# A change to a kernel

A Trainium2 kernel in raw Bass. Each change is traced through the code before it is run; then its result is given, and at the end why.

## The inputs

From the reference program:

~~~python
D_MODEL = 1024
BATCH = 1
SEQ = 1024
DEPTH = 2
H_DN = 4
DK_DN = 128
DV_DN = 128
DN_CONV = 4
DN_CHUNK = 64
H_FOX = 4
D_FOX = 128
D_DIFF = 64
H_DIFF = D_MODEL // (2 * D_DIFF)
ROPE_THETA = 10000.0
Q_BLOCK = 128
D_FF = 128 * ((8 * D_MODEL // 3 + 127) // 128)
FFN_CONV = 3
EPS = 1e-6
N_EVEN = (DEPTH + 1) // 2
N_ODD = DEPTH // 2
DN_QKV = H_DN * (2 * DK_DN + DV_DN)
EV_SIZES = (DN_QKV, H_DN * DV_DN, H_DN, H_DN, H_FOX * D_FOX, H_FOX * D_FOX, H_FOX * D_FOX, H_FOX)
EV_IN = DN_QKV + H_DN * DV_DN + 2 * H_DN + 3 * H_FOX * D_FOX + H_FOX
OD_IN = 3 * D_MODEL
kernel_name = 'hybrid_deltanet_fox_diffattn_convffn'
_drawn_inputs = setup_inputs
def setup_inputs(seed: int = 0) -> dict:
    key = jax.random.key(seed)
    ks = jax.random.split(key, 20)
    f32 = jnp.float32
    nrm = lambda kk, shape, scale: jax.random.normal(kk, shape, f32) * scale
    dt = jnp.exp(jax.random.uniform(ks[5], (N_EVEN, H_DN), f32, math.log(1e-3), math.log(1e-1)))
    return {
        'x': nrm(ks[0], (BATCH, SEQ, D_MODEL), 1.0),
        'ev_norm_w': 1.0 + nrm(ks[1], (N_EVEN, D_MODEL), 0.02),
        'ev_w_in': nrm(ks[2], (N_EVEN, D_MODEL, EV_IN), D_MODEL ** -0.5),
        'dn_conv_w': nrm(ks[3], (N_EVEN, DN_CONV, DN_QKV), DN_CONV ** -0.5),
        'dn_a_log': jnp.log(jax.random.uniform(ks[4], (N_EVEN, H_DN), f32, 1.0, 16.0)),
        'dn_dt_bias': dt + jnp.log(-jnp.expm1(-dt)),
        'dn_norm_w': 1.0 + nrm(ks[6], (N_EVEN, DV_DN), 0.02),
        'fox_f_bias': 2.0 + nrm(ks[7], (N_EVEN, H_FOX), 0.5),
        'ev_w_out': nrm(ks[8], (N_EVEN, D_MODEL, D_MODEL), D_MODEL ** -0.5),
        'od_norm_w': 1.0 + nrm(ks[9], (N_ODD, D_MODEL), 0.02),
        'od_w_in': nrm(ks[10], (N_ODD, D_MODEL, OD_IN), D_MODEL ** -0.5),
        'diff_lambda': nrm(ks[11], (N_ODD, 4, D_DIFF), 0.1),
        'diff_subln_w': 1.0 + nrm(ks[12], (N_ODD, 2 * D_DIFF), 0.02),
        'od_w_out': nrm(ks[13], (N_ODD, D_MODEL, D_MODEL), D_MODEL ** -0.5),
        'ffn_norm_w': 1.0 + nrm(ks[14], (DEPTH, D_MODEL), 0.02),
        'ffn_w_up': nrm(ks[15], (DEPTH, D_MODEL, 2 * D_FF), D_MODEL ** -0.5),
        'ffn_conv_w': nrm(ks[16], (DEPTH, FFN_CONV, D_FF), FFN_CONV ** -0.5),
        'ffn_conv_b': nrm(ks[17], (DEPTH, D_FF), 0.02),
        'ffn_w_down': nrm(ks[18], (DEPTH, D_FF, D_MODEL), D_FF ** -0.5),
        'final_norm_w': 1.0 + nrm(ks[19], (D_MODEL,), 0.02),
    }
def setup_inputs(seed=0):
    import zlib
    import numpy as np
    out = dict(_drawn_inputs(seed))
    spreads = {}
    factors = {'dn_norm_w': 5.028,
     'od_norm_w': 3.233,
     'diff_subln_w': 6.279,
     'ffn_norm_w': 2.696,
     'ffn_conv_b': 4.001,
     'final_norm_w': 2.837}
    for name, (base, spread) in spreads.items():
        noise = np.random.default_rng([zlib.crc32(name.encode()), seed]).standard_normal(out[name].shape)
        drawn = base * np.exp(spread * noise) if base else spread * noise
        out[name] = __import__('jax').numpy.asarray(drawn.astype(out[name].dtype))
    for name, factor in factors.items():
        out[name] = (out[name] * factor).astype(out[name].dtype)
    return out
~~~

## The kernel

This version passes the check below. Parts that the changes do not touch are left out, as marked.

~~~python
from contextlib import ExitStack
import numpy as np
import concourse.bass as bass
from concourse import mybir
F32, F32R, BF16 = mybir.dt.float32, mybir.dt.float32r, mybir.dt.bfloat16
ALU, ACT, AX = mybir.AluOpType, mybir.ActivationFunctionType, mybir.AxisListType
P = 128
D = 1024
S = 1024
KT = D // P
NT = S // P
HALF = 512
H_DN, H_FOX, H_DIFF = 4, 4, 8
DH = 64
CHUNK = 64
FF = 2816
FT = FF // P
GROUPS = FT // 2
EPS = 1e-6
NEG = -1e30
LAMBDA_INIT = 0.8 - 0.6 * float(np.exp(-0.3))
B_SMALL = 0
B_DN = 1
B_Z = B_DN + 3 * H_DN
B_FOX = B_Z + H_DN
B_EVOUT = B_FOX + 3 * H_FOX
B_FFN0 = B_EVOUT + KT
B_DIFF = B_FFN0 + 3 * FT
B_ODOUT = B_DIFF + 3 * H_DIFF
B_FFN1 = B_ODOUT + KT
N_BLOCKS = B_FFN1 + 3 * FT
RING = 3
assert N_BLOCKS % RING == 0
C_NORM = 0
C_DNCONV = C_NORM + 5 * KT
C_FFN = C_DNCONV + 12 * 4
C_DNW = C_FFN + 2 * FT * 4
C_SUBLN = C_DNW + 1
C_LAM = C_SUBLN + 1
C_ROW = C_LAM + 4 * DH
N_COLS = C_ROW + 3
R_BETA, R_G, R_F, R_TAIL = 0, 32, 64, 96
LEVELS = 6
SHARE = (17, 17, 17, 17, 16, 16, 16, 16, 12)
assert sum(SHARE) == 144
HALVES_DONE = [[j for j in range(6) if sum(SHARE[:n]) < 24 * (j + 1) <= sum(SHARE[:n + 1])] for n in range(9)]
assert all(len(x) < 2 for x in HALVES_DONE)
rounds = lambda tile: 2 + tile + max(0, tile - 4)
class Chain:
    def __init__(self, engine, sem):
        self.engine, self.sem, self.start, self.n = engine, sem, 0, 0
    def __call__(self, instruction):
        instruction.then_inc(self.sem, 1)
        self.n += 1
        self.engine.wait_ge(self.sem, self.start + self.n)
    def enter(self, i, per, first=0):
        self.outer, self.per = self.start + self.n, per
        self.start, self.n = i * per + (self.outer - first * per), 0
    def leave(self, count):
        assert self.n == self.per, f"{self.engine}: {self.n} links in the body, not {self.per}"
        self.start, self.n = self.outer + count * self.per, 0
def build(nc, t, debug=None):
    with ExitStack() as ctx:
        sb = lambda name, shape, dt=F32: ctx.enter_context(nc.sbuf_tensor(name, shape, dt))
        X = sb("X", [P, KT, S])
        HNH = sb("HNH", [P, KT, S], F32R)
        HNL = sb("HNL", [P, KT, S], F32R)
        WRAW = sb("WRAW", [P, RING, D])
        WH = sb("WH", [P, RING, D], F32R)
        WL = sb("WL", [P, RING, D], F32R)
        ident = sb("ident", [P, P])
        ones = sb("ones", [P, P])
        cols = sb("cols", [P, N_COLS])
        epsc = sb("epsc", [P, 1])
# ... lines 75 to 77 left out
        def stage(**shapes):
            with ExitStack() as own:
                return {n: own.enter_context(nc.sbuf_tensor(n, s, d)) for n, (s, d) in shapes.items()}
        even = ExitStack()
        CHL = even.enter_context(nc.sbuf_tensor("CHL", [P, S], F32R))
# ... lines 83 to 86 left out
        dn = stage(
            SC=row, TE=([P, NT, P], F32), TKN=([P, NT, P], F32), GLB=([P, 4, 16], F32), SELG=([P, 4, P], F32),
            LM=([P, LEVELS, P], F32), MI=([P, P], F32), te=([P, P], F32), tkn=([P, P], F32), glt=([P, 4, 2], F32),
# ... lines 90 to 94 left out
        att = dict(
            rawq=row, rawk=row, rawv=row, QH=row_r, QL=row_r, KH=row_r, KL=row_r,
            VH=([P, NT, P], F32R), VL=([P, NT, P], F32R), PTH=([P, NT, P], F32R), PTL=([P, NT, P], F32R),
            e0=([P, 2, S], F32), ot=([P, P], F32), sums=([P, 2, 2], F32), nmax=([P, 2], F32), rinv=([P, 4], F32),
        )
        fox = stage(**{f"f_{k}": v for k, v in att.items()}, SELC=([P, 4, P], F32), selc=([P, P], F32R))
        even.close()
        dif = stage(**{f"d_{k}": v for k, v in att.items()}, e1=row, xs=row, cosT=row, sinT=row,
                    sqd=([P, P], F32), dsc=([P, 8], F32))
        ost = stage(xt=([P, 2, S], F32))
        ffn = stage(
            HH=([P, 4, S], F32R), HL=([P, 4, S], F32R), cv=([P, 2, S], F32), hb=([P, S], F32), fp=([P, 2, 4], F32),
# ... lines 107 to 110 left out
        ps = ctx.enter_context(nc.psum_tensor("ps", [P, 8, HALF], F32))
        bank = lambda b, n=1: ps[:, b:b + n, :].rearrange("p b c -> p (b c)")
        names = (
            "consts_in x_in spilled w_split w_split_hi blocks_freed first_half small_consts "
            "sq_done sq_added sum_ready root_ready hn_scaled hn_hi hn_ready out_scaled out_sent out_w "
            "pe_chain act_chain dve_chain stage_end "
            "conv_start conv_taps dn_silu rows_in rows_y rows_abs rows_l rows_scan rows_turned rows_kept "
            "rows_tail glb_ready te_ready chl_ready "
            "dn_loaded dn_staged dn_turn1 dn_square dn_ss dn_root dn_scale dn_turn2 dn_evac2 dn_pair dn_dec dn_exp dn_mask "
# ... lines 120 to 124 left out
        sem = {n: ctx.enter_context(nc.semaphore(n)) for n in names}
        w_loaded = [ctx.enter_context(nc.semaphore(f"w_loaded{i}")) for i in range(RING)]
        dn_stored = [ctx.enter_context(nc.semaphore(f"dn_stored{i}")) for i in range(2)]
        for kind in "fd":
            for n in ("raw_written swapped_q swapped_k roped qk_hi qk_lo turned turn_hi turn_lo scored max_ready exped "
                      "combined pv_done squared ss_ready rootd o_scaled o_turned o_written sel_ready").split():
                sem[f"{kind}_{n}"] = ctx.enter_context(nc.semaphore(f"{kind}_{n}"))
# ... lines 132 to 136 left out
            def load(b, slot, turn):
                sp.dma_start(WRAW[:, slot, :], t["w"][b, :, :]).then_inc(w_loaded[slot], 16)
# ... lines 139 to 145 left out
        def _(pool):
            def split(b, slot, turn):
                pool.wait_ge(w_loaded[slot], turn * 16 + 16)
                pool.tensor_tensor(WH[:, slot, :], WRAW[:, slot, :], ones[:, 0:1].to_broadcast([P, D]), ALU.mult).then_inc(
                    s["w_split_hi"], 1)
                pool.wait_ge(s["w_split_hi"], b + 1)
                pool.tensor_tensor(WL[:, slot, :], WRAW[:, slot, :], WH[:, slot, :], ALU.subtract).then_inc(
                    s["w_split"], 1)
            pool.wait_ge(s["small_consts"], 1)
            for b in range(RING):
                split(b, b, 0)
            with pool.Fori(1, N_BLOCKS // RING) as i:
                for slot in range(RING):
                    pool.wait_ge(s["blocks_freed"], i * RING + slot - RING + 1)
                    split(i * RING + slot, slot, i)
        def stage_end(eng, n):
            eng.drain().then_inc(s["stage_end"], 1)
            eng.wait_ge(s["stage_end"], 3 * n)
        @block.tensor
        def _(pe):
            def split_product(out, wh, wl, xh, xl, first, last):
                pe.matmul(out, wh, xh, start=first, stop=False)
                pe.matmul(out, wh, xl, start=False, stop=False)
                return pe.matmul(out, wl, xh, start=False, stop=last)
# ... lines 170 to 209 left out
            def turn4(bk, src, name=None):
                for h in range(4):
                    tr = pe.transpose(bank(bk)[:, h * P:h * P + P], src[:, h, :], ident[:, :])
                return tr
# ... lines 214 to 294 left out
            def attention(kind, buf, maps, heads, b0, halves_before):
                z = lambda n: s[f"{kind}_{n}"]
                g = lambda n: buf[f"{kind}_{n}"]
                def proj(hp, m0, m1):
                    for m in range(m0, m1):
                        j, k, p = m // 24, m % 24 // 3, m % 3
                        slot, half = (b0 + j // 2) % RING, j % 2
                        if m % 48 == 0:
                            pe.wait_ge(s["w_split"], 3 * hp + (b0 + j // 2 + 1))
                        if m % 24 == 0 and not (isinstance(hp, int) and hp == 0 and j < 2):
                            pe.wait_ge(z("raw_written"), 6 * hp + (j - 1))
                        cs, ts = slice(k * P, k * P + P), slice(half * HALF, half * HALF + HALF)
                        mm = pe.matmul(bank(half), (WL if p == 2 else WH)[:, slot, cs],
                                       (HNL if p == 1 else HNH)[:, k, ts], start=m % 24 == 0, stop=m % 24 == 23)
                        if m % 24 == 23:
                            mm.then_inc(s["first_half"] if half == 0 else s["blocks_freed"], 1)
# ... lines 311 to 332 left out
                def turn(h, tt, r):
                    done = 14 * h + (rounds(tt) + r)
                    if r == 0:
                        pe.wait_ge(z("combined" if kind == "d" else "exped"), 8 * h + tt + 1)
                    pe.wait_ge(z("turn_lo"), done)
                    for j in range(4 * r, min(4 * r + 4, tt + 1)):
                        tr = pe.transpose(bank(6)[:, (j - 4 * r) * P:(j - 4 * r + 1) * P],
                                          g("e0")[:, tt % 2, j * P:j * P + P], ident[:, :])
                    tr.then_inc(z("turned"), 1)
                def turn_v(h):
                    for r in range(2):
                        if r == 0:
                            pe.wait_ge(z("raw_written"), 6 * h + 6)
                        if r or not (isinstance(h, int) and h == 0):
                            pe.wait_ge(z("turn_lo"), 14 * h + r)
                        for j in range(4):
                            tr = pe.transpose(bank(6)[:, j * P:j * P + P],
                                              g("rawv")[:, (4 * r + j) * P:(4 * r + j + 1) * P], ident[:, :])
                        tr.then_inc(z("turned"), 1)
                def values(h, tt):
                    pe.wait_ge(z("turn_lo"), 14 * h + rounds(tt + 1))
                    if not (isinstance(h, int) and h == 0 and tt == 0):
                        pe.wait_ge(z("o_written"), 8 * h + tt)
                    for j in range(tt + 1):
                        mm = split_product(bank(7)[:, 0:P], g("PTH")[:, j, :], g("PTL")[:, j, :], g("VH")[:, j, :],
                                           g("VL")[:, j, :], j == 0, j == tt)
                    mm.then_inc(z("pv_done"), 1)
                def turn_o(h, tt):
                    pe.wait_ge(z("o_scaled"), 8 * h + tt + 1)
                    pe.transpose(bank(7)[:, 2 * P:3 * P], g("ot")[:, :], ident[:, :]).then_inc(z("o_turned"), 1)
                def head(h, nxt):
                    turn_v(h)
                    if not (isinstance(h, int) and h == 0):
                        turn_o(h - 1, NT - 1)
                    m = 0
                    for tt in range(NT + 1):
                        a, b = (6, SHARE[tt]) if tt < NT else (4, 8)
                        a, b = m + a, m + b
                        if tt < NT:
                            scores(h, tt)
                        if tt:
                            turn(h, tt - 1, 0)
                        if nxt is not None:
                            proj(nxt, m, a)
                        if tt >= 2:
                            turn_o(h, tt - 2)
                        if tt > 4:
                            turn(h, tt - 1, 1)
                        if nxt is not None:
                            proj(nxt, a, b)
                        if tt:
                            values(h, tt - 1)
                        m += SHARE[tt]
                        if nxt is not None:
                            proj(nxt, b, m)
                proj(0, 0, 144)
                head(0, 1)
                with pe.Fori(1, heads - 1) as h:
# ... lines 391 to 393 left out
            def out_projection(b0, first_k):
                for m in range(KT):
                    b = b0 + m
                    if m >= 2:
                        pe.wait_ge(s["out_added"], first_k + m - 1)
                    for half in range(2):
                        pe.wait_ge(s["w_split"], b + 1)
                        for k in range(KT):
                            if m == 0 and half == 0:
                                pe.wait_ge(s["o_split"], first_k + k + 1)
                            cs, ts = slice(k * P, k * P + P), slice(half * HALF, half * HALF + HALF)
                            mm = split_product(bank(2 * (m % 2) + half), WH[:, b % RING, cs], WL[:, b % RING, cs],
                                               HNH[:, k, ts], HNL[:, k, ts], k == 0, k == KT - 1)
                        mm.then_inc(s["first_half"] if half == 0 else s["blocks_freed"], 1)
# ... lines 408 to 459 left out
        def _(act):
# ... lines 461 to 578 left out
            def attention(kind, buf, maps, heads, b0, half0, o_tile, links):
                z = lambda n: s[f"{kind}_{n}"]
                g = lambda n: buf[f"{kind}_{n}"]
                scale = DH ** -0.5 if kind == "d" else 1.0
                def evacuate(hp, j):
                    if j % 2 == 0:
                        act.wait_ge(s["first_half"], 3 * hp + (half0 + j // 2 + 1))
                    else:
                        act.wait_ge(s["blocks_freed"], 3 * hp + (b0 + j // 2 + 1))
                    dst = g(("rawq", "rawk", "rawv")[j // 2])[:, (j % 2) * HALF:(j % 2 + 1) * HALF]
                    act.activation(dst, bank(j % 2), ACT.Copy,
                                   scale=P ** -0.5 if kind == "f" and j < 2 else 1.0).then_inc(z("raw_written"), 1)
                    if kind == "d" and j in (1, 3):
                        if j == 3:
                            act.wait_ge(z("roped"), 2 * hp + 1)
                        act.wait_ge(z("raw_written"), 6 * hp + j + 1)
                        raw = g(("rawq", "rawk")[j // 2])
                        for a, b in ((0, 32), (32, 0), (64, 96), (96, 64)):
                            act.dma_start(buf["xs"][a:a + 32, :], raw[b:b + 32, :]).then_inc(
                                z("swapped_q" if j == 1 else "swapped_k"), 16)
                def qk_high(h, which):
                    name, raw = ("QH", "rawq") if which == 0 else ("KH", "rawk")
                    if which == 0:
                        act.wait_ge(z("raw_written"), 6 * h + 4)
                        if kind == "d":
                            act.wait_ge(z("roped"), 2 * h + 2)
                    act.activation(g(name)[:, :], g(raw)[:, :], ACT.Copy).then_inc(z("qk_hi"), 1)
                def o_root(h, tt):
                    if kind == "d":
                        act.wait_ge(z("pv_done"), 8 * h + tt + 1)
                        act.activation(buf["sqd"][:, :], bank(7)[:, 0:P], ACT.Square,
                                       accum_out=buf["dsc"][:, 0:1]).then_inc(z("squared"), 1)
                        act.wait_ge(z("ss_ready"), 8 * h + tt + 1)
                        link(act.activation(buf["dsc"][:, 2:3], buf["dsc"][:, 1:2], ACT.Ln))
                        act.activation(buf["dsc"][:, 2:3], buf["dsc"][:, 2:3], ACT.Exp, scale=-0.5).then_inc(
                            z("rootd"), 1)
                def o_write(h, tt):
                    act.wait_ge(z("o_turned"), 8 * h + tt + 1)
                    act.activation(X[:, o_tile + h, tt * P:(tt + 1) * P], bank(7)[:, 2 * P:3 * P], ACT.Copy,
                                   scale=small[:, 40:41] if kind == "d" else 1.0).then_inc(z("o_written"), 1)
                def turned_high(h, tt, r):
                    act.wait_ge(z("turned"), 14 * h + (rounds(tt) + r + 1))
                    if r == 0 and tt:
                        act.wait_ge(z("pv_done"), 8 * h + tt)
                    c = min(4, tt + 1 - 4 * r)
                    act.activation(g("PTH")[:, 4 * r:4 * r + c, :],
                                   bank(6)[:, 0:c * P].rearrange("p (j c) -> p j c", j=c), ACT.Copy).then_inc(
                        z("turn_hi"), 1)
                def exponent(h, tt, m):
                    n = P * (tt + 1)
                    if m == 0 and tt >= 2:
                        act.wait_ge(z("turned"), 14 * h + rounds(tt - 1))
                    act.wait_ge(z("max_ready"), (8 * h + tt) * maps + m + 1)
                    act.activation(g("e0")[:, tt % 2, 0:n] if m == 0 else buf["e1"][:, 0:n], bank(2 + 2 * m, 2)[:, 0:n],
                                   ACT.Exp, bias=g("nmax")[:, m:m + 1], scale=scale,
                                   accum_out=g("sums")[:, tt % 2, m:m + 1]).then_inc(z("exped"), 1)
                def head(h, nxt):
                    for r in range(2):
                        act.wait_ge(z("turned"), 14 * h + r + 1)
                        act.activation(g("VH")[:, 4 * r:4 * r + 4, :], bank(6).rearrange("p (j c) -> p j c", j=4),
                                       ACT.Copy).then_inc(z("turn_hi"), 1)
                    if not (isinstance(h, int) and h == 0):
                        o_root(h - 1, NT - 1)
                        o_write(h - 1, NT - 1)
                    act.wait_ge(z("qk_lo"), 2 * h + 2)
                    for tt in range(NT + 1):
                        if tt >= 2:
                            o_root(h, tt - 2)
                        if tt:
                            turned_high(h, tt - 1, 0)
                        if tt < NT:
                            exponent(h, tt, 0)
                        elif nxt is not None:
                            qk_high(nxt, 0)
                        if tt >= 2:
                            o_write(h, tt - 2)
                        if tt > 4:
                            turned_high(h, tt - 1, 1)
                        if tt < NT and maps == 2:
                            exponent(h, tt, 1)
                        if nxt is not None:
                            if tt == NT:
                                qk_high(nxt, 1)
                            for j in HALVES_DONE[tt]:
                                evacuate(nxt, j)
                for j in range(6):
                    evacuate(0, j)
                act.preload_act_table_set(exp_ln)
                qk_high(0, 0)
# ... lines 668 to 676 left out
            def out_projection(x_src, first):
                for k in range(KT):
                    act.activation(HNH[:, k, :], X[:, k, :], ACT.Copy).then_inc(s["o_hi"], 1)
                for m in range(KT):
                    if m >= 2:
                        act.wait_ge(s["out_added"], first + m - 1)
                    act.dma_start(ost["xt"][:, m % 2, :], x_src[m * P:(m + 1) * P, :]).then_inc(s["x_back"], 16)
                    act.wait_ge(s["x_back"], 16 * (first + m + 1))
# ... lines 685 to 729 left out
        def _(dve):
# ... lines 731 to 784 left out
            SC = dn["SC"]
# ... lines 786 to 885 left out
            def attention(kind, buf, maps, heads, links):
                z = lambda n: s[f"{kind}_{n}"]
                g = lambda n: buf[f"{kind}_{n}"]
                def rope(hp, which):
                    raw, name = (g("rawq"), "swapped_q") if which == 0 else (g("rawk"), "swapped_k")
                    dve.wait_ge(z(name), 64 * hp + 64)
                    link(dve.tensor_tensor(buf["xs"][:, :], buf["xs"][:, :], buf["sinT"][:, :], ALU.mult))
                    link(dve.tensor_tensor(raw[:, :], raw[:, :], buf["cosT"][:, :], ALU.mult))
                    dve.tensor_tensor(raw[:, :], raw[:, :], buf["xs"][:, :], ALU.add).then_inc(z("roped"), 1)
                def qk_low(h, which):
                    hi, lo, raw = (("QH", "QL", "rawq"), ("KH", "KL", "rawk"))[which]
                    dve.wait_ge(z("qk_hi"), 2 * h + which + 1)
                    dve.tensor_tensor(g(lo)[:, :], g(raw)[:, :], g(hi)[:, :], ALU.subtract).then_inc(z("qk_lo"), 1)
                def o_sum(h, tt):
                    if kind == "d":
                        dve.wait_ge(z("squared"), 8 * h + tt + 1)
                        ss, x, ri = buf["dsc"][:, 0:1], buf["dsc"][:, 1:2], g("rinv")[:, tt % 4:tt % 4 + 1]
                        link(dve.tensor_scalar(x, ss, ri, ri, ALU.mult, ALU.mult))
                        dve.tensor_scalar(x, x, 1.0 / P, EPS, ALU.mult, ALU.add).then_inc(z("ss_ready"), 1)
                def o_scale(h, tt):
                    ri = g("rinv")[:, tt % 4:tt % 4 + 1]
                    if kind == "d":
                        x, y, w = buf["dsc"][:, 1:2], buf["dsc"][:, 2:3], buf["dsc"][:, 3:4]
                        dve.wait_ge(z("rootd"), 8 * h + tt + 1)
                        link(dve.tensor_scalar(w, y, y, x, ALU.mult, ALU.mult))
                        link(dve.tensor_scalar(w, w, -0.5, 1.5, ALU.mult, ALU.add))
                        link(dve.tensor_scalar(w, w, y, ri, ALU.mult, ALU.mult))
                        f = w
                    else:
                        dve.wait_ge(z("pv_done"), 8 * h + tt + 1)
                        f = ri
                    if tt or not (isinstance(h, int) and h == 0):
                        dve.wait_ge(z("o_turned"), 8 * h + tt)
                    dve.tensor_scalar(g("ot")[:, :], bank(7)[:, 0:P], f, None, ALU.mult).then_inc(z("o_scaled"), 1)
                def maximum(h, tt, m):
                    dve.wait_ge(z("scored"), (8 * h + tt) * maps + m + 1)
                    nm = g("nmax")[:, m:m + 1]
                    op = dve.tensor_reduce(nm, bank(2 + 2 * m, 2)[:, 0:P * (tt + 1)], AX.X, ALU.max, negate=True)
                    if kind == "d":
                        link(op)
                        op = dve.tensor_scalar(nm, nm, DH ** -0.5, None, ALU.mult)
                    op.then_inc(z("max_ready"), 1)
                def turned_low(h, tt, r):
                    dve.wait_ge(z("turn_hi"), 14 * h + (rounds(tt) + r + 1))
                    c = min(4, tt + 1 - 4 * r)
                    dve.tensor_tensor(g("PTL")[:, 4 * r:4 * r + c, :],
                                      bank(6)[:, 0:c * P].rearrange("p (j c) -> p j c", j=c),
                                      g("PTH")[:, 4 * r:4 * r + c, :], ALU.subtract).then_inc(z("turn_lo"), 1)
                def combine(h, tt):
                    n = P * (tt + 1)
                    dve.wait_ge(z("exped"), (8 * h + tt + 1) * maps)
                    su = lambda m: g("sums")[:, tt % 2, m:m + 1]
                    link(dve.reciprocal(g("rinv")[:, tt % 4:tt % 4 + 1], su(0)))
                    if kind == "d":
                        w = buf["dsc"][:, 4:5]
                        link(dve.reciprocal(w, su(1)))
                        link(dve.tensor_scalar(w, w, su(0), small[:, 41:42], ALU.mult, ALU.mult))
                        dve.scalar_tensor_tensor(out=g("e0")[:, tt % 2, 0:n], in0=buf["e1"][:, 0:n], scalar=w,
                                                 in1=g("e0")[:, tt % 2, 0:n], op0=ALU.mult, op1=ALU.add).then_inc(
                            z("combined"), 1)
                def head(h, nxt):
                    if kind == "f":
                        dve.tensor_copy(buf["selc"][:, :], buf["SELC"][:, h, :]).then_inc(z("sel_ready"), 1)
                    for r in range(2):
                        dve.wait_ge(z("turn_hi"), 14 * h + r + 1)
                        dve.tensor_tensor(g("VL")[:, 4 * r:4 * r + 4, :], bank(6).rearrange("p (j c) -> p j c", j=4),
                                          g("VH")[:, 4 * r:4 * r + 4, :], ALU.subtract).then_inc(z("turn_lo"), 1)
                    if not (isinstance(h, int) and h == 0):
                        o_sum(h - 1, NT - 1)
                        o_scale(h - 1, NT - 1)
                    for tt in range(NT + 1):
                        if tt >= 2:
                            o_sum(h, tt - 2)
                        if tt < NT:
                            maximum(h, tt, 0)
                        if tt >= 2:
                            o_scale(h, tt - 2)
                        if tt:
                            turned_low(h, tt - 1, 0)
                        if tt == NT and nxt is not None:
                            qk_low(nxt, 0)
                        if tt < NT and maps == 2:
                            maximum(h, tt, 1)
                        if tt > 4:
                            turned_low(h, tt - 1, 1)
                        if tt < NT:
                            combine(h, tt)
                        elif nxt is not None:
                            qk_low(nxt, 1)
                        if kind == "d" and nxt is not None and tt == 4:
                            rope(nxt, 0)
                        if kind == "d" and nxt is not None and tt == 7:
                            rope(nxt, 1)
                if kind == "d":
                    rope(0, 0)
                    rope(0, 1)
                qk_low(0, 0)
                qk_low(0, 1)
                head(0, 1)
                with dve.Fori(1, heads - 1) as h:
                    link.enter(h, links, 1)
# ... lines 987 to 991 left out
            def out_projection(b0, first):
                for k in range(KT):
                    dve.wait_ge(s["o_hi"], first + k + 1)
                    dve.tensor_tensor(HNL[:, k, :], X[:, k, :], HNH[:, k, :], ALU.subtract).then_inc(s["o_split"], 1)
                dve.wait_ge(s["o_split"], first + KT)
                for m in range(KT):
                    dve.wait_ge(s["blocks_freed"], b0 + m + 1)
                    dve.wait_ge(s["x_back"], 16 * (first + m + 1))
                    dve.tensor_tensor(X[:, m, :], bank(2 * (m % 2), 2), ost["xt"][:, m % 2, :], ALU.add).then_inc(
                        s["out_added"], 1)
# ... lines 1002 to 1062 left out
            link(dve.tensor_tensor(e[:, DH:2 * DH], lam(2), lam(3), ALU.mult))
            dve.tensor_reduce(small[:, 42:44], e[:, 0:2 * DH].rearrange("p (a b) -> p a b", a=2), AX.X, ALU.add).then_inc(
                s["rows_scan"], 1)
            dve.tensor_scalar(small[:, 40:41], col(C_SUBLN), 1.0 - LAMBDA_INIT, None, ALU.mult).then_inc(s["rows_scan"], 1)
            dve.wait_ge(s["rows_l"], 3)
            link(dve.tensor_tensor(small[:, 41:42], small[:, 45:46], small[:, 44:45], ALU.subtract))
            link(dve.tensor_scalar(small[:, 41:42], small[:, 41:42], -LAMBDA_INIT, None, ALU.add))
            attention("d", dif, 2, H_DIFF, 76)
            stage_end(dve, 8)
            out_projection(B_ODOUT, 8)
            stage_end(dve, 9)
# ... lines 1074 to 1077 left out
def _constants():
# ... lines 1079 to 1097 left out
    out["cosT"] = np.tile(np.cos(ang), (4, 1))
    out["sinT"] = np.concatenate([-np.sin(ang), np.sin(ang)] * 2)
    return {n: np.ascontiguousarray(a, dtype=np.float32) for n, a in out.items()}
def _column_blocks(w):
    n = w.shape[1] // P
    return w.reshape(KT, P, n, P).transpose(2, 1, 0, 3).reshape(n, P, D)
# ... lines 1104 to 1106 left out
    part = lambda n: w_in[:, at[n]:at[n + 1]]
# ... lines 1108 to 1140 left out
    for r, sign, bias, alog in ((R_BETA, -1.0, None, None), (R_G, 1.0, a["dn_dt_bias"][0], a["dn_a_log"][0]),
                                (R_F, -1.0, a["fox_f_bias"][0], None)):
# ... lines 1143 to 1148 left out
def kernel(**inputs):
# ... lines 1150 to 1153 left out
    t = {n: nc.dram_tensor(f"in_{n}", a.shape, mybir.dt.from_np(a.dtype), kind="ExternalInput").ap()
         for n, a in arrays.items()}
    t["out"] = nc.dram_tensor("out_T", [D, S], F32, kind="ExternalOutput").ap()
    t["qkv"] = nc.dram_tensor("qkv_scratch", [12, P, S], F32, kind="Internal").ap()
    t["spill"] = nc.dram_tensor("x_scratch", [D, S], F32, kind="Internal").ap()
# ... lines 1159 to 1162 left out
~~~

## The check

Each version is built for the chip and then run in the instruction-level simulator with its race detector on. The run must end, and the outputs must be finite and agree with the reference within bounds. A version can fail by a data race, a semaphore race, a deadlock, NaN or inf, wrong values, a read of memory that it has not written, or a refusal by the build. The simulator fills memory that was never written with NaN and refuses most reads of bytes that still belong to an earlier tile.

## Change 1, to the kernel above

~~~diff
--- before.py
+++ after.py
@@ -41,11 +41,12 @@
 N_COLS = C_ROW + 3
 R_BETA, R_G, R_F, R_TAIL = 0, 32, 64, 96
 LEVELS = 6
-SHARE = (17, 17, 17, 17, 16, 16, 16, 16, 12)
+SHARE = (27, 25, 22, 18, 15, 11, 8, 4, 14)
 assert sum(SHARE) == 144
 HALVES_DONE = [[j for j in range(6) if sum(SHARE[:n]) < 24 * (j + 1) <= sum(SHARE[:n + 1])] for n in range(9)]
 assert all(len(x) < 2 for x in HALVES_DONE)
-rounds = lambda tile: 2 + tile + max(0, tile - 4)
+V_ROUNDS = (0, 2)
+rounds = lambda tile: 2 + tile + max(0, tile - 4) if tile else 1
 class Chain:
     def __init__(self, engine, sem):
         self.engine, self.sem, self.start, self.n = engine, sem, 0, 0
@@ -100,7 +101,7 @@
         fox = stage(**{f"f_{k}": v for k, v in att.items()}, SELC=([P, 4, P], F32), selc=([P, P], F32R))
         even.close()
         dif = stage(**{f"d_{k}": v for k, v in att.items()}, e1=row, xs=row, cosT=row, sinT=row,
-                    sqd=([P, P], F32), dsc=([P, 8], F32))
+                    dsc=([P, 8], F32))
         ost = stage(xt=([P, 2, S], F32))
         ffn = stage(
             HH=([P, 4, S], F32R), HL=([P, 4, S], F32R), cv=([P, 2, S], F32), hb=([P, S], F32), fp=([P, 2, 4], F32),
@@ -113,7 +114,7 @@
         names = (
             "consts_in x_in spilled w_split w_split_hi blocks_freed first_half small_consts "
             "sq_done sq_added sum_ready root_ready hn_scaled hn_hi hn_ready out_scaled out_sent out_w "
-            "pe_chain act_chain dve_chain stage_end "
+            "pe_chain pool_chain act_chain dve_chain stage_end "
             "conv_start conv_taps dn_silu rows_in rows_y rows_abs rows_l rows_scan rows_turned rows_kept "
             "rows_tail glb_ready te_ready chl_ready "
             "dn_loaded dn_staged dn_turn1 dn_square dn_ss dn_root dn_scale dn_turn2 dn_evac2 dn_pair dn_dec dn_exp dn_mask "
@@ -151,13 +152,44 @@
                 pool.wait_ge(s["w_split_hi"], b + 1)
                 pool.tensor_tensor(WL[:, slot, :], WRAW[:, slot, :], WH[:, slot, :], ALU.subtract).then_inc(
                     s["w_split"], 1)
+            def split_next(b, place, turn):
+                pool.wait_ge(s["blocks_freed"], b - RING + 1)
+                split(b, place % RING, turn + place // RING)
+            def split_run(b0, b1):
+                rounds = (b1 - b0) // RING
+                if rounds:
+                    with pool.Fori(0, rounds) as i:
+                        for j in range(RING):
+                            split_next(i * RING + (b0 + j), b0 + j, i)
+                for b in range(b0 + rounds * RING, b1):
+                    split_next(b, b, 0)
+            link = Chain(pool, s["pool_chain"])
+            def rope(h, which):
+                raw, name = (dif["d_rawq"], "swapped_q") if which == 0 else (dif["d_rawk"], "swapped_k")
+                pool.wait_ge(s[f"d_{name}"], 64 * h + 64)
+                link(pool.tensor_tensor(dif["xs"][:, :], dif["xs"][:, :], dif["sinT"][:, :], ALU.mult))
+                link(pool.tensor_tensor(raw[:, :], raw[:, :], dif["cosT"][:, :], ALU.mult))
+                pool.tensor_tensor(raw[:, :], raw[:, :], dif["xs"][:, :], ALU.add).then_inc(s["d_roped"], 1)
+            def qk_low(h, which):
+                hi, lo, raw = (("QH", "QL", "rawq"), ("KH", "KL", "rawk"))[which]
+                pool.wait_ge(s["d_qk_hi"], 2 * h + which + 1)
+                pool.tensor_tensor(dif[f"d_{lo}"][:, :], dif[f"d_{raw}"][:, :], dif[f"d_{hi}"][:, :],
+                                   ALU.subtract).then_inc(s["d_qk_lo"], 1)
             pool.wait_ge(s["small_consts"], 1)
             for b in range(RING):
                 split(b, b, 0)
-            with pool.Fori(1, N_BLOCKS // RING) as i:
-                for slot in range(RING):
-                    pool.wait_ge(s["blocks_freed"], i * RING + slot - RING + 1)
-                    split(i * RING + slot, slot, i)
+            split_run(RING, B_DIFF + RING)
+            with pool.Fori(0, H_DIFF) as h:
+                link.enter(h, 4)
+                for part in range(3):
+                    if part == 2:
+                        qk_low(h, 0)
+                        qk_low(h, 1)
+                    split_next(3 * h + (B_DIFF + 3 + part), B_DIFF + 3 + part, h)
+                    if part < 2:
+                        rope(h, part)
+            link.leave(H_DIFF)
+            split_run(B_DIFF + 3 * H_DIFF + 3, N_BLOCKS)
         def stage_end(eng, n):
             eng.drain().then_inc(s["stage_end"], 1)
             eng.wait_ge(s["stage_end"], 3 * n)
@@ -339,52 +371,50 @@
                         tr = pe.transpose(bank(6)[:, (j - 4 * r) * P:(j - 4 * r + 1) * P],
                                           g("e0")[:, tt % 2, j * P:j * P + P], ident[:, :])
                     tr.then_inc(z("turned"), 1)
-                def turn_v(h):
-                    for r in range(2):
-                        if r == 0:
-                            pe.wait_ge(z("raw_written"), 6 * h + 6)
-                        if r or not (isinstance(h, int) and h == 0):
-                            pe.wait_ge(z("turn_lo"), 14 * h + r)
-                        for j in range(4):
-                            tr = pe.transpose(bank(6)[:, j * P:j * P + P],
-                                              g("rawv")[:, (4 * r + j) * P:(4 * r + j + 1) * P], ident[:, :])
-                        tr.then_inc(z("turned"), 1)
+                def turn_v(h, r):
+                    if r == 0:
+                        pe.wait_ge(z("raw_written"), 6 * h + 6)
+                    if r or not (isinstance(h, int) and h == 0):
+                        pe.wait_ge(z("turn_lo"), 14 * h + V_ROUNDS[r])
+                    for j in range(4):
+                        tr = pe.transpose(bank(6)[:, j * P:j * P + P],
+                                          g("rawv")[:, (4 * r + j) * P:(4 * r + j + 1) * P], ident[:, :])
+                    tr.then_inc(z("turned"), 1)
                 def values(h, tt):
-                    pe.wait_ge(z("turn_lo"), 14 * h + rounds(tt + 1))
-                    if not (isinstance(h, int) and h == 0 and tt == 0):
-                        pe.wait_ge(z("o_written"), 8 * h + tt)
+                    pe.wait_ge(z("turn_lo"), 14 * h + (rounds(tt) + (2 if tt >= 4 else 1)))
                     for j in range(tt + 1):
                         mm = split_product(bank(7)[:, 0:P], g("PTH")[:, j, :], g("PTL")[:, j, :], g("VH")[:, j, :],
                                            g("VL")[:, j, :], j == 0, j == tt)
                     mm.then_inc(z("pv_done"), 1)
                 def turn_o(h, tt):
                     pe.wait_ge(z("o_scaled"), 8 * h + tt + 1)
+                    if not (isinstance(h, int) and h == 0 and tt == 0):
+                        pe.wait_ge(z("o_written"), 8 * h + tt)
                     pe.transpose(bank(7)[:, 2 * P:3 * P], g("ot")[:, :], ident[:, :]).then_inc(z("o_turned"), 1)
                 def head(h, nxt):
-                    turn_v(h)
-                    if not (isinstance(h, int) and h == 0):
-                        turn_o(h - 1, NT - 1)
                     m = 0
                     for tt in range(NT + 1):
-                        a, b = (6, SHARE[tt]) if tt < NT else (4, 8)
-                        a, b = m + a, m + b
+                        n = SHARE[tt] if nxt is not None else 0
                         if tt < NT:
                             scores(h, tt)
                         if tt:
                             turn(h, tt - 1, 0)
-                        if nxt is not None:
-                            proj(nxt, m, a)
+                        else:
+                            turn_v(h, 0)
+                        proj(nxt, m, m + n // 3)
+                        if tt > 4:
+                            turn(h, tt - 1, 1)
+                        proj(nxt, m + n // 3, m + n * 2 // 3)
+                        if tt == 1:
+                            turn_v(h, 1)
                         if tt >= 2:
                             turn_o(h, tt - 2)
-                        if tt > 4:
-                            turn(h, tt - 1, 1)
-                        if nxt is not None:
-                            proj(nxt, a, b)
+                        elif tt == 0 and not (isinstance(h, int) and h == 0):
+                            turn_o(h - 1, NT - 1)
                         if tt:
                             values(h, tt - 1)
-                        m += SHARE[tt]
-                        if nxt is not None:
-                            proj(nxt, b, m)
+                        proj(nxt, m + n * 2 // 3, m + n)
+                        m += n
                 proj(0, 0, 144)
                 head(0, 1)
                 with pe.Fori(1, heads - 1) as h:
@@ -579,15 +609,15 @@
             def attention(kind, buf, maps, heads, b0, half0, o_tile, links):
                 z = lambda n: s[f"{kind}_{n}"]
                 g = lambda n: buf[f"{kind}_{n}"]
-                scale = DH ** -0.5 if kind == "d" else 1.0
+                scale = DH ** -0.5 if kind == "d" else P ** -0.5
                 def evacuate(hp, j):
                     if j % 2 == 0:
                         act.wait_ge(s["first_half"], 3 * hp + (half0 + j // 2 + 1))
                     else:
                         act.wait_ge(s["blocks_freed"], 3 * hp + (b0 + j // 2 + 1))
                     dst = g(("rawq", "rawk", "rawv")[j // 2])[:, (j % 2) * HALF:(j % 2 + 1) * HALF]
-                    act.activation(dst, bank(j % 2), ACT.Copy,
-                                   scale=P ** -0.5 if kind == "f" and j < 2 else 1.0).then_inc(z("raw_written"), 1)
+                    act.activation(dst, bank(j % 2), ACT.Copy, scale=scale if j < 2 else 1.0).then_inc(
+                        z("raw_written"), 1)
                     if kind == "d" and j in (1, 3):
                         if j == 3:
                             act.wait_ge(z("roped"), 2 * hp + 1)
@@ -606,10 +636,12 @@
                 def o_root(h, tt):
                     if kind == "d":
                         act.wait_ge(z("pv_done"), 8 * h + tt + 1)
-                        act.activation(buf["sqd"][:, :], bank(7)[:, 0:P], ACT.Square,
+                        act.activation(bank(7)[:, P:2 * P], bank(7)[:, 0:P], ACT.Square,
+                                       scale=g("rinv")[:, tt % 4:tt % 4 + 1],
                                        accum_out=buf["dsc"][:, 0:1]).then_inc(z("squared"), 1)
-                        act.wait_ge(z("ss_ready"), 8 * h + tt + 1)
-                        link(act.activation(buf["dsc"][:, 2:3], buf["dsc"][:, 1:2], ACT.Ln))
+                        act.wait_ge(z("squared"), 8 * h + tt + 1)
+                        link(act.activation(buf["dsc"][:, 2:3], buf["dsc"][:, 0:1], ACT.Ln, scale=1.0 / P,
+                                            bias=epsc[:, :]))
                         act.activation(buf["dsc"][:, 2:3], buf["dsc"][:, 2:3], ACT.Exp, scale=-0.5).then_inc(
                             z("rootd"), 1)
                 def o_write(h, tt):
@@ -630,37 +662,42 @@
                         act.wait_ge(z("turned"), 14 * h + rounds(tt - 1))
                     act.wait_ge(z("max_ready"), (8 * h + tt) * maps + m + 1)
                     act.activation(g("e0")[:, tt % 2, 0:n] if m == 0 else buf["e1"][:, 0:n], bank(2 + 2 * m, 2)[:, 0:n],
-                                   ACT.Exp, bias=g("nmax")[:, m:m + 1], scale=scale,
+                                   ACT.Exp, bias=g("nmax")[:, m:m + 1],
                                    accum_out=g("sums")[:, tt % 2, m:m + 1]).then_inc(z("exped"), 1)
+                def v_high(h, r):
+                    act.wait_ge(z("turned"), 14 * h + V_ROUNDS[r] + 1)
+                    act.activation(g("VH")[:, 4 * r:4 * r + 4, :], bank(6).rearrange("p (j c) -> p j c", j=4),
+                                   ACT.Copy).then_inc(z("turn_hi"), 1)
                 def head(h, nxt):
-                    for r in range(2):
-                        act.wait_ge(z("turned"), 14 * h + r + 1)
-                        act.activation(g("VH")[:, 4 * r:4 * r + 4, :], bank(6).rearrange("p (j c) -> p j c", j=4),
-                                       ACT.Copy).then_inc(z("turn_hi"), 1)
-                    if not (isinstance(h, int) and h == 0):
-                        o_root(h - 1, NT - 1)
-                        o_write(h - 1, NT - 1)
-                    act.wait_ge(z("qk_lo"), 2 * h + 2)
                     for tt in range(NT + 1):
                         if tt >= 2:
                             o_root(h, tt - 2)
+                        elif tt == 0 and not (isinstance(h, int) and h == 0):
+                            o_root(h - 1, NT - 1)
                         if tt:
                             turned_high(h, tt - 1, 0)
+                        else:
+                            v_high(h, 0)
                         if tt < NT:
                             exponent(h, tt, 0)
-                        elif nxt is not None:
-                            qk_high(nxt, 0)
-                        if tt >= 2:
-                            o_write(h, tt - 2)
                         if tt > 4:
                             turned_high(h, tt - 1, 1)
                         if tt < NT and maps == 2:
                             exponent(h, tt, 1)
+                        if tt == 1:
+                            v_high(h, 1)
+                        if tt >= 2:
+                            o_write(h, tt - 2)
+                        elif tt == 0 and not (isinstance(h, int) and h == 0):
+                            o_write(h - 1, NT - 1)
                         if nxt is not None:
-                            if tt == NT:
-                                qk_high(nxt, 1)
+                            if tt == 0:
+                                act.wait_ge(z("qk_lo"), 2 * h + 2)
                             for j in HALVES_DONE[tt]:
                                 evacuate(nxt, j)
+                            if tt == NT - 1:
+                                qk_high(nxt, 0)
+                                qk_high(nxt, 1)
                 for j in range(6):
                     evacuate(0, j)
                 act.preload_act_table_set(exp_ln)
@@ -886,12 +923,6 @@
             def attention(kind, buf, maps, heads, links):
                 z = lambda n: s[f"{kind}_{n}"]
                 g = lambda n: buf[f"{kind}_{n}"]
-                def rope(hp, which):
-                    raw, name = (g("rawq"), "swapped_q") if which == 0 else (g("rawk"), "swapped_k")
-                    dve.wait_ge(z(name), 64 * hp + 64)
-                    link(dve.tensor_tensor(buf["xs"][:, :], buf["xs"][:, :], buf["sinT"][:, :], ALU.mult))
-                    link(dve.tensor_tensor(raw[:, :], raw[:, :], buf["cosT"][:, :], ALU.mult))
-                    dve.tensor_tensor(raw[:, :], raw[:, :], buf["xs"][:, :], ALU.add).then_inc(z("roped"), 1)
                 def qk_low(h, which):
                     hi, lo, raw = (("QH", "QL", "rawq"), ("KH", "KL", "rawk"))[which]
                     dve.wait_ge(z("qk_hi"), 2 * h + which + 1)
@@ -899,13 +930,13 @@
                 def o_sum(h, tt):
                     if kind == "d":
                         dve.wait_ge(z("squared"), 8 * h + tt + 1)
-                        ss, x, ri = buf["dsc"][:, 0:1], buf["dsc"][:, 1:2], g("rinv")[:, tt % 4:tt % 4 + 1]
-                        link(dve.tensor_scalar(x, ss, ri, ri, ALU.mult, ALU.mult))
-                        dve.tensor_scalar(x, x, 1.0 / P, EPS, ALU.mult, ALU.add).then_inc(z("ss_ready"), 1)
+                        dve.tensor_scalar(buf["dsc"][:, 1:2], buf["dsc"][:, 0:1], 1.0 / P, EPS, ALU.mult, ALU.add).then_inc(
+                            z("ss_ready"), 1)
                 def o_scale(h, tt):
                     ri = g("rinv")[:, tt % 4:tt % 4 + 1]
                     if kind == "d":
                         x, y, w = buf["dsc"][:, 1:2], buf["dsc"][:, 2:3], buf["dsc"][:, 3:4]
+                        dve.wait_ge(z("ss_ready"), 8 * h + tt + 1)
                         dve.wait_ge(z("rootd"), 8 * h + tt + 1)
                         link(dve.tensor_scalar(w, y, y, x, ALU.mult, ALU.mult))
                         link(dve.tensor_scalar(w, w, -0.5, 1.5, ALU.mult, ALU.add))
@@ -920,24 +951,26 @@
                 def maximum(h, tt, m):
                     dve.wait_ge(z("scored"), (8 * h + tt) * maps + m + 1)
                     nm = g("nmax")[:, m:m + 1]
-                    op = dve.tensor_reduce(nm, bank(2 + 2 * m, 2)[:, 0:P * (tt + 1)], AX.X, ALU.max, negate=True)
-                    if kind == "d":
-                        link(op)
-                        op = dve.tensor_scalar(nm, nm, DH ** -0.5, None, ALU.mult)
-                    op.then_inc(z("max_ready"), 1)
+                    dve.tensor_reduce(nm, bank(2 + 2 * m, 2)[:, 0:P * (tt + 1)], AX.X, ALU.max, negate=True).then_inc(
+                        z("max_ready"), 1)
                 def turned_low(h, tt, r):
                     dve.wait_ge(z("turn_hi"), 14 * h + (rounds(tt) + r + 1))
                     c = min(4, tt + 1 - 4 * r)
                     dve.tensor_tensor(g("PTL")[:, 4 * r:4 * r + c, :],
                                       bank(6)[:, 0:c * P].rearrange("p (j c) -> p j c", j=c),
                                       g("PTH")[:, 4 * r:4 * r + c, :], ALU.subtract).then_inc(z("turn_lo"), 1)
+                def v_low(h, r):
+                    dve.wait_ge(z("turn_hi"), 14 * h + V_ROUNDS[r] + 1)
+                    dve.tensor_tensor(g("VL")[:, 4 * r:4 * r + 4, :], bank(6).rearrange("p (j c) -> p j c", j=4),
+                                      g("VH")[:, 4 * r:4 * r + 4, :], ALU.subtract).then_inc(z("turn_lo"), 1)
                 def combine(h, tt):
                     n = P * (tt + 1)
-                    dve.wait_ge(z("exped"), (8 * h + tt + 1) * maps)
+                    dve.wait_ge(z("exped"), (8 * h + tt) * maps + 1)
                     su = lambda m: g("sums")[:, tt % 2, m:m + 1]
                     link(dve.reciprocal(g("rinv")[:, tt % 4:tt % 4 + 1], su(0)))
                     if kind == "d":
                         w = buf["dsc"][:, 4:5]
+                        dve.wait_ge(z("exped"), (8 * h + tt + 1) * maps)
                         link(dve.reciprocal(w, su(1)))
                         link(dve.tensor_scalar(w, w, su(0), small[:, 41:42], ALU.mult, ALU.mult))
                         dve.scalar_tensor_tensor(out=g("e0")[:, tt % 2, 0:n], in0=buf["e1"][:, 0:n], scalar=w,
@@ -946,41 +979,35 @@
                 def head(h, nxt):
                     if kind == "f":
                         dve.tensor_copy(buf["selc"][:, :], buf["SELC"][:, h, :]).then_inc(z("sel_ready"), 1)
-                    for r in range(2):
-                        dve.wait_ge(z("turn_hi"), 14 * h + r + 1)
-                        dve.tensor_tensor(g("VL")[:, 4 * r:4 * r + 4, :], bank(6).rearrange("p (j c) -> p j c", j=4),
-                                          g("VH")[:, 4 * r:4 * r + 4, :], ALU.subtract).then_inc(z("turn_lo"), 1)
-                    if not (isinstance(h, int) and h == 0):
-                        o_sum(h - 1, NT - 1)
-                        o_scale(h - 1, NT - 1)
                     for tt in range(NT + 1):
                         if tt >= 2:
                             o_sum(h, tt - 2)
+                        elif tt == 0 and not (isinstance(h, int) and h == 0):
+                            o_sum(h - 1, NT - 1)
+                        if tt == 0:
+                            v_low(h, 0)
                         if tt < NT:
                             maximum(h, tt, 0)
+                        if tt:
+                            turned_low(h, tt - 1, 0)
                         if tt >= 2:
                             o_scale(h, tt - 2)
-                        if tt:
-                            turned_low(h, tt - 1, 0)
-                        if tt == NT and nxt is not None:
-                            qk_low(nxt, 0)
+                        elif tt == 0 and not (isinstance(h, int) and h == 0):
+                            o_scale(h - 1, NT - 1)
                         if tt < NT and maps == 2:
                             maximum(h, tt, 1)
                         if tt > 4:
                             turned_low(h, tt - 1, 1)
+                        if tt == 1:
+                            v_low(h, 1)
                         if tt < NT:
                             combine(h, tt)
-                        elif nxt is not None:
+                        if kind == "f" and nxt is not None and tt == NT - 1:
+                            qk_low(nxt, 0)
                             qk_low(nxt, 1)
-                        if kind == "d" and nxt is not None and tt == 4:
-                            rope(nxt, 0)
-                        if kind == "d" and nxt is not None and tt == 7:
-                            rope(nxt, 1)
-                if kind == "d":
-                    rope(0, 0)
-                    rope(0, 1)
-                qk_low(0, 0)
-                qk_low(0, 1)
+                if kind == "f":
+                    qk_low(0, 0)
+                    qk_low(0, 1)
                 head(0, 1)
                 with dve.Fori(1, heads - 1) as h:
                     link.enter(h, links, 1)
@@ -1067,7 +1094,7 @@
             dve.wait_ge(s["rows_l"], 3)
             link(dve.tensor_tensor(small[:, 41:42], small[:, 45:46], small[:, 44:45], ALU.subtract))
             link(dve.tensor_scalar(small[:, 41:42], small[:, 41:42], -LAMBDA_INIT, None, ALU.add))
-            attention("d", dif, 2, H_DIFF, 76)
+            attention("d", dif, 2, H_DIFF, 6 * NT)
             stage_end(dve, 8)
             out_projection(B_ODOUT, 8)
             stage_end(dve, 9)
~~~

### Trace

1. The diff, in order:
   - `SHARE` is redistributed. `V_ROUNDS` is added and `rounds` changes, which alters the counts on `turned`, `turn_hi` and `turn_lo`.
   - `sqd` is dropped from `dif`, and `pool_chain` is added.
   - Pool gets `split_next`, `split_run`, `rope` and `qk_low` on `xs`, `rawq`/`rawk`, `QL`/`KL`, with a loop over `H_DIFF`.
   - PE: `turn_v` takes `r`. In `values` the `o_written` wait goes; in `turn_o` it appears. `head` is reordered over banks 0, 1, 6 and 7.
   - ACT: the score scale moves to `evacuate`. `o_root` squares into `bank(7)[:, P:2 * P]`. `v_high`, `qk_high` and `o_write` move.
   - DVE: `rope` goes, as do the `maximum` scaling and one `o_sum` link. `v_low` is added, `combine` splits its wait, and links go from 76 to `6 * NT`.

2. Rounds on bank 6. PE order is V0 (index 0), tile 0 (1), V1 (2), tile 1 (3), tile 4 (6, 7), tile 7 (12, 13). `rounds(0)=1`, `rounds(1)=3`, `rounds(4)=6`, `rounds(7)=12`. The total is 14 per head. `values(h,0)` waits for `turn_lo` 14h+2, meaning V0 and tile 0; `values(h,7)` waits for 14h+14. The counts agree.

3. `SHARE` sums run 27, 52, 74, 92, 107, 118, 126, 130, 144. Halves finish at tt 0, 1, 2, 4, 6, 8, one each. m=48 falls in tt=1 and needs `raw_written` 6hp+1, from ACT's tt=0. m=96 falls in tt=4 and needs 6hp+3, from tt=2. m=120 falls in tt=6 and needs 6hp+4, from tt=4. Is `rawv` overwritten before `turn_v(h, 1)` reads it at tt=1? Half 4 is evacuated only at tt=6 and half 5 at tt=8, so no.

4. Pool blocks. `B_DIFF` is 103 and `N_BLOCKS` is 201. `split_run(3, 106)` makes 34 rounds plus block 105: slot 0, turn 35. The head loop gives 106 (slot 1, turn 35), 107 (slot 2, turn 35), 108 (slot 0, turn 36), and ends at 129. `split_run(130, 201)` makes 23 rounds plus 199 and 200. Every block occurs once, with its own slot and turn.

5. Can Pool deadlock? Iteration h waits for the q block of head h, ropes q, waits for the k block, ropes k, then waits for `qk_hi`, and lastly for the v block. PE frees q in tt=1 and k in tt=4 of the previous head; ACT runs `qk_high` at tt=7; v frees at tt=8. Head h+1's q block is split during iteration h, before head h projects it. For head 0, all six evacuations precede `qk_high(0, 0)`, and half 3 needs only `rope(0, 0)`. No cycle appears. `link` has 4 uses per trip, which matches `enter(h, 4)`.

6. `rope` operands are all SBUF, legal for GpSimd. WAR on `xs`: half 3's DMA waits for `roped` 2hp+1, and the next head's half 1 comes after `qk_high` waited for 2h+2. Who orders Pool after the loads of `cosT` and `sinT`? The printed Pool lines wait only for `swapped_q`, an ACT DMA. The line that loads the tables and the engine that waits for them are left out, so this stays a possible race that cannot be judged.

7. `qk_high(nxt, ...)` at tt=7 overwrites `QH` and `KH`. Could `scores(h, 7)` still read them? ACT has passed `exponent(h, 7, ...)`, which waits for `max_ready`, which waits for `scored`. The reads are over. `evacuate(nxt, 0)` follows the wait for `qk_lo` 2h+2, so `rawq` is free.

8. Arithmetic. For `d`, q is scaled by `DH ** -0.5` at evacuation, and both the maximum and the exponent drop it. Square with `scale=rinv` sums (rinv·pv)², and `Ln` takes x/P plus `epsc`. DVE forms the same x in `dsc[:, 1:2]` and does one Newton step. Values hold. The Square output is fp32 in PSUM, legal for ScalarE. `rinv` was written in `combine`, ahead of `pv_done`. DVE links: 3 in `combine` and 3 in `o_scale`, times 8, is 48; the old 76 was 48 + 16 + 8 + 4. These agree.

9. `e0`: at tt=2 the exponent waits for `turned` 14h+3, which covers tile 0. `e1`: `maximum(tt, 1)` follows `combine(tt-1)` on DVE. `dsc[:, 0:1]` is rewritten only after `pv_done` of the next tile; PE issues that after `turn_o`, which waits for `o_scaled`, itself after `ss_ready`. These close.

10. Bank 7. At step tt PE runs `turn_o(h, tt - 2)` and then `values(h, tt - 1)`. Formerly `values(h, tt-1)` waited for `o_written` 8h+tt-1, so ACT's read of tile tt-2 was over. Now `turn_o(h, tt-2)` waits for `o_written` 8h+tt-2, which covers only tile tt-3. What holds `values(h, tt-1)` behind `o_write(h, tt-2)`?

11. Take h=0, tt=3. PE: `turn_o(0,1)` increments `o_turned` to 2. Then `values(0,2)` waits for `turn_lo` ≥ 5 and writes `bank(7)[:, 0:P]`. ACT: `turned_high(0,2,0)`, exponents, then `o_write(0,1)`, which waits for `o_turned` ≥ 2 and reads `bank(7)[:, 2 * P:3 * P]`. `turn_lo` 5 needs only `turned_high(0,2,0)`, earlier on ACT than `o_write(0,1)`. Neither side waits for the other once `o_turned` fires. At tt=8 the same holds for `values(h,7)` and `o_write(h,6)`.

12. Do disjoint columns save it? Byte ranges differ (0:128 against 256:384), so no value is overwritten. The Trainium skill's PSUM page says a TensorE write and a ScalarE read of one bank and quadrant collide even at disjoint columns, and that colliding readers mostly get wrong data. Both are in bank 7 on all 128 partitions. The pair is an unordered bank conflict.

13. Other bank 7 pairs. `o_scale(h, tt-2)` is closed by `o_scaled` before `turn_o`. The Square write is closed by `rootd`, then `o_scaled`. `turn_o` against the earlier `o_write` is closed by the moved wait. DVE's `o_scale(h, tt-1)` waits for `pv_done` and may also meet the late `o_write(h, tt-2)`, with the same cause.

14. Weighing. Counts, links, slots and values hold. The missing order between `values` and the previous tile's `o_write` recurs for both attention kinds; the unseen table load adds a smaller risk of the same class. Because the bytes are disjoint, a detector that looks only at bytes would let the pair through, which leaves a real chance of a pass. The expected failure is a conflict on PSUM bank 7.

Verdict before the run: it fails with a data race (chance of passing: 42 in 100).

### Result

The version failed with a data race.

~~~text
PsumBankConflict: PSUM bank conflict (core 0): Activation READ(ps) and the earlier PE WRITE(ps) both use PSUM bank 7, partitions 0-31, and nothing orders them: the earlier instruction is PE instruction #2196 and engine Activation is only synchronized with PE instructions through #2190.
Prior Instruction I-1707 :  PE Matmult out=[dt.float32@ps_set+3584:[[4096, 128], [1, 128]]] in=[dt.float32r@f_VH_set+128:[[1024, 128], [1, 128]], dt.float32r@f_PTL_set+128:[[1024, 128], [1, 128]]] start_tensor_calc=False stop_tensor_calc=True tile_size=(128, 128) tile_position=(0, 0)  update:S[f_pv_done]++1
Current Instruction I-7565 : ACT Activation wait:S[f_o_turned]>=1 out=[dt.float32@X_set+4096:[[8192, 128], [1, 128]]] in=[dt.float32@ps_set+3840:[[4096, 128], [1, 128]], 0, 1, 0] func=ActivationFunctionType.Copy  update:S[f_o_written]++1
~~~

## Trying a fix

Steps 10 to 12 found it. ACT I-7565 waits f_o_turned>=1: o_write(0, 0) reading bank 7 from offset 3840. PE I-1707, #2196, ends values(0, 1) at 3584. The o_written wait must precede values; there it also covers turn_o.

~~~diff
--- before.py
+++ after.py
@@ -383,4 +383,6 @@
                 def values(h, tt):
                     pe.wait_ge(z("turn_lo"), 14 * h + (rounds(tt) + (2 if tt >= 4 else 1)))
+                    if not (isinstance(h, int) and h == 0 and tt == 0):
+                        pe.wait_ge(z("o_written"), 8 * h + tt)
                     for j in range(tt + 1):
                         mm = split_product(bank(7)[:, 0:P], g("PTH")[:, j, :], g("PTL")[:, j, :], g("VH")[:, j, :],
@@ -389,6 +391,4 @@
                 def turn_o(h, tt):
                     pe.wait_ge(z("o_scaled"), 8 * h + tt + 1)
-                    if not (isinstance(h, int) and h == 0 and tt == 0):
-                        pe.wait_ge(z("o_written"), 8 * h + tt)
                     pe.transpose(bank(7)[:, 2 * P:3 * P], g("ot")[:, :], ident[:, :]).then_inc(z("o_turned"), 1)
                 def head(h, nxt):
~~~

values(h, tt) now follows every earlier o_write, and pv_done passes that order to the Square and o_scale of the same tile. ACT needs only scores, turns and V rounds that PE issues before values, so no printed cycle appears. The count is the one used before the change. The remaining risk is a hidden second fault, chiefly Pool's reads of cosT and sinT, whose load and waits are left out. Chance of passing: 73 in 100.

The patched version passed the check.

The run confirms that the `o_written` wait ahead of `values` removes the conflict (simulator only, not on a chip). The patch cures the fault. It gives up `values` overlapping the previous tile's `o_write`. The forecast's "ACT needs only scores, turns and V rounds" is false: `turned_high` also waits for `pv_done`, and `o_write` for `o_turned`, both from PE work issued earlier. Pool's "waits are left out" is false too: `rope` prints its own.

## Why change 1 failed

The deciding rule is bank × quadrant, whatever the columns. It comes from the Trainium skill's PSUM page, which says that such accesses collide and that a colliding read mostly returns wrong data. Before the change the `o_written` wait stood in `values` and protected these lines. A chip would be harmed if the two accesses overlap in time.

The trace in hindsight. The forecast of a failure was right. Steps 10 to 12 decided it. The case worked in step 11, h=0 and tt=3, is real, but the message meets the pair one tile earlier, at tt=2.

Step 6 is false in "wait only for `swapped_q`": `split_next` puts a `blocks_freed` wait for 104 in front of the first rope. Its doubt rested on left-out lines. The patched version leaves `rope` as it was and passed with the race detector on, so the check found no race on `cosT` or `sinT`.

Step 8 took `epsc` as EPS, whose fill is not printed. Step 14's doubt about a byte-only detector is settled by the message.

Step 13 is false in its DVE pair as a general claim: apart from the last tile of the last fox head, that pair was already ordered in the failing version. Before `o_scale(h, tt-1)` DVE runs `turned_low(h, tt, 0)` (`v_low` of the next head after the last tile), whose `turn_hi` comes from an ACT instruction later than `o_write(h, tt-2)`. The last head has no next head, and the lines that finish it are left out, so for its last tile in the fox kind the failing version's order cannot be judged; in the patched version the `o_written` wait in `values` and then `pv_done` order it.

To carry over. When a semaphore wait moves from one PE instruction to another that shares a PSUM bank and quadrant, recount which tile's access by the other engine it still covers for every PE write to that bank and quadrant, disjoint columns included.
